# A change to a kernel

A Trainium2 kernel in raw Bass. Each change is traced through the code before it is run; then its result is given, and at the end why.

## The inputs

From the reference program:

~~~python
D_MODEL = 1024
BATCH = 1
SEQ = 512
DEPTH = 1
CHUNK = 64
QBLK = 128
MEM_LEN = 256
EPS = 1e-6
POOL_WIDTH = D_MODEL // 4
POOL_GROUPS = 4
POOL_GDIM = POOL_WIDTH // POOL_GROUPS
POOL_WINDOWS = (2, 4, 8, 16)
RWKV_WIDTH = D_MODEL // 4
RWKV_HEAD = 64
RWKV_HEADS = RWKV_WIDTH // RWKV_HEAD
D_DECAY_LORA = 64
D_AAA_LORA = 64
D_GATE_LORA = 128
RWKV_COLS = 3 * RWKV_WIDTH + D_DECAY_LORA + D_AAA_LORA + D_GATE_LORA
RWKV_SPLITS = tuple(int(i) for i in np.cumsum(
    [RWKV_WIDTH, RWKV_WIDTH, RWKV_WIDTH, D_DECAY_LORA, D_AAA_LORA]))
RWKV_GN_EPS = 64e-5
DIFF_WIDTH = D_MODEL // 2
DIFF_HEADS = 4
DIFF_VDIM = DIFF_WIDTH // DIFF_HEADS
DIFF_QK = DIFF_VDIM // 2
DIFF_COLS = 3 * DIFF_WIDTH
P_IN = POOL_WIDTH + RWKV_COLS + DIFF_COLS
XA_HEADS = 4
XA_HEAD = D_MODEL // XA_HEADS
D_FF = 2816
CONV_W = 3
F32 = jnp.float32
SGU_CHUNK = 128
SGU_GROUPS = 4
SGU_GROUP_DIM = 128
SGU_WIDTH = SGU_GROUPS * SGU_GROUP_DIM
N_HEADS = 8
HEAD_DIM = 64
IDX_HEADS = 8
IDX_DIM = 64
def setup_inputs(seed=0):
    out = dict(first_inputs(seed))
    for name, value in second_inputs(seed + 1).items():
        if name != "x":
            out[name + "_2"] = value
    for name, value in third_inputs(seed + 2).items():
        if name != "x":
            out[name + "_3"] = value
    return out
def setup_inputs(seed=0):
    import zlib
    import numpy as np
    out = dict(_drawn_inputs(seed))
    spreads = {}
    factors = {'xa_norm_g': 4.752, 'mem_norm_g': 3.297, 'xa_q_norm': 3.771, 'xa_k_norm': 4.059}
    for name, (base, spread) in spreads.items():
        noise = np.random.default_rng([zlib.crc32(name.encode()), seed]).standard_normal(out[name].shape)
        drawn = base * np.exp(spread * noise) if base else spread * noise
        out[name] = __import__('jax').numpy.asarray(drawn.astype(out[name].dtype))
    for name, factor in factors.items():
        out[name] = (out[name] * factor).astype(out[name].dtype)
    return out
~~~

## The kernel

This version passes the check below. Parts that the changes do not touch are left out, as marked.

~~~python
from contextlib import ExitStack, contextmanager
import math
import numpy as np
import concourse.bass as bass
from concourse import mybir
F32 = mybir.dt.float32
F32R = mybir.dt.float32r
ALU = mybir.AluOpType
ACT = mybir.ActivationFunctionType
AX = mybir.AxisListType.X
P = 128
D = 1024
# ... lines 13 to 22 left out
HD = 64
C3 = 88
NC3 = T3 // C3
# ... lines 26 to 32 left out
TOPK = 128
NEG = -1.0e30
# ... lines 35 to 58 left out
    ident = np.eye(P)
# ... lines 60 to 94 left out
    causal = np.where(i[None, :] <= i[:, None], 0.0, NEG)
    causal88 = np.zeros((P, 2 * C3))
    causal88[:C3, :C3] = np.where(np.arange(C3)[None, :] <= np.arange(C3)[:, None], 0.0, NEG)
    parts = {"c_square": sq, "c_levels_r": lr, "c_levels_g": lg, "c_recip_count": recip_count,
             "c_chunk_keep": chunk_keep, "c_gdn_keep": gdn_keep, "c_dist": dist, "c_cos": cos, "c_sin": sin,
             "c_causal": causal, "c_causal88": causal88}
# ... lines 101 to 135 left out
        at = slice(j * D // of, (j + 1) * D // of)
# ... lines 137 to 143 left out
        at = slice(j * D // of, (j + 1) * D // of)
# ... lines 145 to 148 left out
    def lo_upto(self, eng, n):
        while self.lo_next <= min(n, self.total - 1):
            self.split_lo(eng, self.lo_next)
            self.lo_next += 1
# ... lines 153 to 169 left out
    def __init__(self, K, ctx, steps, rows, shape, norm=None, parts=ROW_PARTS, at=None, split=0):
        self.parts, self.split = parts, split
        self.norm, self.tiles = norm, shape[0] if len(shape) > 1 else 1
        self.nc, self.slabs, self.rows, self.steps, self.n0 = K.nc, K.slabs, rows, steps, K.slabs.n
# ... lines 174 to 217 left out
    def ahead_lo(self, dve, steps):
        for i in steps:
            self.slabs.lo_upto(dve, self.n0 + min(i + 2, self.steps))
            if i + self.parts < self.steps:
                self._rows_lo(dve, i + self.parts)
# ... lines 223 to 229 left out
    nc.tensor.matmul(to, lhsT[0], rhs[0], start=start, stop=False)
    nc.tensor.matmul(to, lhsT[0], rhs[1], start=False, stop=False)
    return nc.tensor.matmul(to, lhsT[1], rhs[0], start=False, stop=stop)
def warm(K, bank, count, cols=512):
    for _ in range(count):
        K.nc.tensor.matmul(K.ps[:, bank, 0:cols], K.ident, K.sq[:, 0:cols], start=True, stop=True)
class Chain:
    def __init__(self, eng, sem):
        self.eng, self.sem, self.n = eng, sem, 0
# ... lines 239 to 242 left out
class Core:
    def __init__(self, nc, ctx, stream, total):
        self.nc, self.ctx = nc, ctx
        self.ps = ctx.enter_context(nc.psum_tensor("ps", [P, 8, 512], F32))
        self.slabs = Slabs(nc, ctx, stream, total)
# ... lines 248 to 251 left out
        self.xn = ctx.enter_context(nc.sbuf_tensor("xn", [P, KT, T3], F32))
        self.eps = ctx.enter_context(nc.sbuf_tensor("eps", [P, 7], F32))
        self.ident, self.ones, self.blk, self.rot, self.upper = (self.sq[:, n * P:(n + 1) * P] for n in range(5))
# ... lines 255 to 259 left out
        self.count, self.in_use, self.cleared = 0, [], []
    def sem(self, name):
        self.count += 1
        self.in_use.append(self.nc.alloc_semaphore(name=f"{name}_{self.count}"))
        return self.in_use[-1]
# ... lines 265 to 272 left out
        self.cleared, self.in_use = self.in_use, []
# ... lines 274 to 279 left out
    def pick(self, h, n, rows=8):
        return self.ident[0:rows, h:h + 1].to_broadcast((rows, n))
    def buf(self, ctx, name, shape, dtype=F32):
        self.count += 1
        return ctx.enter_context(self.nc.sbuf_tensor(f"{name}_{self.count}", shape, dtype))
    def next_at(self):
        return -(-self.nc.sbuf_base // WORD) * WORD
    def over(self, name, shape, at):
        return self.nc.alloc_sbuf_tensor_at(name, shape, F32R, offset=at)
    def at(self, name, shape, at):
        return self.nc.alloc_sbuf_tensor_at(name, shape, F32, offset=at)
# ... lines 291 to 295 left out
    def moving(self, ctx, name, shape, pitch=0, at=OPERAND_AT):
# ... lines 297 to 299 left out
    rows = space[:, 0:math.prod(shape[:-1]) * pitch].rearrange("p (r n) -> p r n", n=pitch)[:, :, 0:shape[-1]]
# ... lines 301 to 328 left out
    def __init__(self, K, ctx, src, dst, gain, cols, arrived=None):
        self.arrived = arrived
        self.K, self.src, self.dst, self.gain, (self.lo, self.hi) = K, src, dst, gain, cols
# ... lines 332 to 340 left out
        K, nc = self.K, self.K.nc
# ... lines 342 to 346 left out
        for rows, a, b in self.lots:
            nc.scalar.activation(self.rstd[0:rows, a:b], K.ps[0:rows, 3 + a:3 + b, 0], ACT.Sqrt, bias=K.eps_col[0:rows, :], scale=1.0 / D).then_inc(self.rooted, 1)
    def tensor(self, pe):
        K, nc = self.K, self.K.nc
# ... lines 351 to 360 left out
        K, nc = self.K, self.K.nc
# ... lines 362 to 377 left out
def norm_stage(K, src, dst, gain, cols, transfers=None):
# ... lines 379 to 396 left out
def residual_norm(K, ctx, gain, cols, arrived=None):
    return Norm(K, ctx, lambda k: K.h[:, k, :], lambda k: K.xn[:, k, :], gain, cols, arrived)
class Group:
    def __init__(self, feed, banks, first, steps, filled, filled_before=0, joint=False):
        self.feed, self.banks, self.first, self.steps, self.filled, self.joint = feed, banks, first, steps, filled, joint
        self.before = filled_before
# ... lines 403 to 435 left out
    def __init__(self, K, ctx, gain, n, scale=None, known=False, arrived=None, src=None, like=None, apart=False, at=OPERAND_AT):
        self.K, self.n, self.arrived, self.bias = K, n, arrived, K.eps_col
# ... lines 438 to 455 left out
        K = self.K
        self.gain, self.split, self.known, self.before = gain, split, known, None
# ... lines 458 to 461 left out
        self.split, self.before = True, before
# ... lines 463 to 472 left out
        self.K.nc.vector.scalar_tensor_tensor(out=self.lo[:, k], in0=self.shaped(self.src(k)), scalar=self.K.vec(self.gain, k),
                                              in1=self.hi[:, k].bitcast(F32), op0=ALU.mult, op1=ALU.subtract).then_inc(self.lo_ready, 1)
# ... lines 475 to 486 left out
        K = self.K
# ... lines 488 to 492 left out
        K = self.K
        act.wait_ge(self.summed, 1)
        for rows, a, b in self.lots:
# ... lines 496 to 498 left out
        for rows, a, b in self.lots:
            self.K.nc.vector.reciprocal(self.rstd[0:rows, a:b], self.rstd[0:rows, a:b]).then_inc(self.inverted, 1)
    def spreads(self, pe):
        K = self.K
# ... lines 503 to 508 left out
        K = self.K
# ... lines 510 to 515 left out
        self.h, self.gains, self.bias = K.h, gains, K.eps_squared
# ... lines 517 to 521 left out
        self.K.nc.vector.scalar_tensor_tensor(out=self.lo[:, k, META:T3], in0=self.h[:, k, 0:S], scalar=self.gains.both[:, k:k + 1],
                                              in1=self.hi[:, k, META:T3].bitcast(F32), op0=ALU.mult, op1=ALU.subtract).then_inc(self.lo_ready, 1)
# ... lines 524 to 549 left out
        self.K, self.ins, self.meta = K, ins, K.xn[:, :, 0:META]
# ... lines 551 to 554 left out
        K, nc = self.K, self.K.nc
# ... lines 556 to 565 left out
        self.K, self.h, self.to, self.rows, self.factor = K, K.h, K.xn, rows, factor
# ... lines 567 to 616 left out
    def __init__(self, K, rows, name, tiles, banks, behind=0, early=False, first=0):
        self.K, self.nc, self.slabs, self.rows, self.tiles, self.count = K, K.nc, K.slabs, rows, tiles, tiles + behind
        self.n = rows.n
        self.n0 = K.slabs.n
        K.slabs.n += self.count
        self.halves = [(0, self.n)] if self.n <= 512 else [(0, self.n // 2), (self.n // 2, self.n)]
        self.cut, self.first = banks, first
# ... lines 624 to 638 left out
    def product(self, pe, i, at=None, beside=None):
        slabs, rows, n = self.slabs, self.rows, self.n0 + i
        at = self.tile(i) if at is None else at
# ... lines 642 to 678 left out
        rows, slabs = self.rows, self.slabs
# ... lines 680 to 700 left out
        rows, slabs = self.rows, self.slabs
# ... lines 702 to 718 left out
    def ahead_lo(self, dve, i):
        self.slabs.lo_upto(dve, self.n0 + min(i + 3, self.count + 1))
class Ffn(Columns):
    def __init__(self, K, ctx, name, rows, ups, downs, parts=None):
# ... lines 723 to 732 left out
    def ahead_lo(self, dve, i):
        self.slabs.lo_upto(dve, self.n0 + min(i + 3, self.count))
    def tensor(self, pe):
        slabs, rows, nc = self.slabs, self.rows, self.nc
# ... lines 737 to 781 left out
    def add_residual(self, dve, cols, then=None):
# ... lines 783 to 808 left out
        self.K, self.then = K, then
# ... lines 810 to 832 left out
        K, feed, then = self.K, self.feed, self.then
# ... lines 834 to 843 left out
        self.K, self.minus_lambda, self.ins = K, minus_lambda, ins
# ... lines 845 to 867 left out
        self.K, self.u, self.y, self.ins, self.w = K, pool_u, y, ins, w
# ... lines 869 to 872 left out
        self.arrived, self.chain = K.sem("pool_arrived"), K.sem("pool_chain")
# ... lines 874 to 899 left out
        K = self.K
# ... lines 901 to 903 left out
        K = self.K
# ... lines 905 to 908 left out
def front_1_stage(K, y, pool_u, z, V, diff_qk, diff_v, dist, minus_lambda, pooled, ins):
    nc = K.nc
    POOL, QK, DV, TILES = 8, 10, 18, 22
# ... lines 912 to 924 left out
        rows = Rows(K, local, "mix_norm_g", S, arrived=K.x_arrived)
        cols = Columns(K, rows, "mix1", TILES, 6)
# ... lines 927 to 1177 left out
        self.K, self.nc, self.groups, self.sets = K, K.nc, groups, sets
# ... lines 1179 to 1182 left out
        at = flat[g * SQUARE:(g + 1) * SQUARE, n * self.per * self.unit + g * SQUARE:]
# ... lines 1184 to 1189 left out
        nc, rows = self.nc, self.groups * SQUARE
# ... lines 1191 to 1210 left out
        nc, rows = self.nc, self.groups * SQUARE
# ... lines 1212 to 1222 left out
def rwkv_chunk_stage(K, V, tok, out, ins):
    nc = K.nc
    (_, a_t, b_t, k_t, r_t, _, _) = V
    (a_tok, v_tok) = tok
    (x1, x2, rbk) = out
    rb, rk = rbk[0:CH], rbk[CH:P]
    PAIRS, LOTS = 2, 4
# ... lines 1230 to 1241 left out
        arrived, zeroed, b_zeroed, a_zeroed, unit_set, chain, a_ready, b_ready, r_ready, placed, ak_masked, rb_masked, w_filled, w_out, zh_filled, turned_h, zh_out, invh_out, dh_filled, low_out, low_ready, x_filled = (K.sem(f"rwkv_{n}") for n in (
            "masks_arrived", "blocks_zeroed", "b_zeroed", "A_zeroed", "unit_set", "chunk_chain", "a_blocks_ready", "b_blocks_ready", "r_blocks_ready",
            "inverses_placed", "ak_masked", "rb_masked", "w_filled", "w_out", "zh_filled", "turned_h", "zh_out", "invh_out", "dh_filled", "low_out", "low_ready", "x_filled"))
# ... lines 1245 to 1500 left out
def rwkv_scan_stage(K, V, tok, mats, y, memory):
# ... lines 1502 to 1505 left out
    PAIRS = 2
    with ExitStack() as local:
# ... lines 1508 to 1512 left out
        u_filled, u_ready, s_filled, s_ready, y_filled, y_out, chain, cleared = (K.sem(n) for n in (
# ... lines 1514 to 1667 left out
def head_norm_stage(K, groups, beside, jobs, tile_rows, tile_count):
# ... lines 1669 to 1679 left out
    with ExitStack() as local:
# ... lines 1681 to 1700 left out
        def take(e, n):
            src, place, t0, k = lots[n]
# ... lines 1703 to 1711 left out
        with K.stage() as block:
            @block.tensor
            def _(pe):
# ... lines 1715 to 1734 left out
                def spreads(n):
# ... lines 1736 to 1741 left out
                    for i, (a, b) in enumerate(token_tiles(n)):
                        if heads == 1:
                            value = rstd[0:b - a, n, i:i + 1].to_broadcast((b - a, P))
                        else:
                            value = pair[0:b - a, n % 2, i].rearrange("p h r -> p (h r)")
# ... lines 1747 to 1761 left out
            def _(act):
                for at in range(0, firsts[G], 2):
                    nc.scalar.activation(square[:, at, 0:sources[at].shape[-1]], sources[at], ACT.Square).then_inc(squared, 1)
                def roots(n):
                    _, _, width, times = groups[n]
                    act.wait_ge(summed, n + 1)
                    for rows, a, b in shares(n):
                        nc.scalar.activation(rstd[0:rows, n, a:b], sums_at(n, rows, a, b), ACT.Sqrt, bias=K.eps_times[times][0:rows, :], scale=times / width).then_inc(rooted, 1)
# ... lines 1770 to 1789 left out
            def _(dve):
# ... lines 1791 to 1808 left out
                for n in range(G + 2):
                    if n < G:
                        inverses(n)
                    if n >= 2:
                        applications(n - 2)
# ... lines 1814 to 1820 stand in the diff
    kmax = units[0][2]
    value_rows = value_rows or rows
    flat = K.ps[:].rearrange("p b n -> p (b n)")
    dts = (width + P - 1) // P
    drows = P if paired else min(width, P)
# ... lines 1826 to 1832 left out
    with ExitStack() as local:
        p = K.buf(local, "probs", [P, KEEP, parts, kmax * rows])
        s = K.buf(local, "scores", [P, 2, parts, kmax * rows]) if bias else None
# ... lines 1836 to 1841 stand in the diff
            lo = (u % 2) * 1024 + part * 512
            return flat[0:rows, lo:lo + n]
        def stream(sp):
            if woven:
                woven.sync(sp)
# ... lines 1847 to 1849 left out
        with K.stage() as block:
# ... lines 1851 to 1854 left out
            def _(pe):
                def score(u):
                    keys = units[u][2] * rows
                    if u >= 2:
                        pe.wait_ge(exped if bias is None else maxed, parts * (u - 1))
# ... lines 1860 to 1889 left out
                def values(u):
# ... lines 1891 to 1894 left out
                    for d in range(dts):
                        for t in range(kt):
                            last = nc.tensor.matmul(K.ps[0:drows, 6 + u % 2, d * rows:(d + 1) * rows], value(h, t, d), pT[0:value_rows, u % depth, t, :], start=t == 0, stop=t == kt - 1)
# ... lines 1898 to 1903 stand in the diff
                        woven.tensor(pe, n)
            @block.vector
            def _(dve):
                link = Chain(dve, chain)
                def maxima(u):
                    keys = units[u][2] * rows
# ... lines 1910 to 1949 left out
            def _(act):
# ... lines 1951 to 1959 left out
                def turned_out(u):
                    kt = units[u][2]
                    act.wait_ge(turned, u + 1)
                    if u >= depth:
                        act.wait_ge(o_filled, (u - depth) // 2 + 1 if paired else u - 1)
# ... lines 1965 to 1968 left out
                def out_pair(u):
                    m = u // 2
                    if u % 2:
                        act.wait_ge(o_filled, m + 1)
                        nc.scalar.activation(place(units[u], 0), K.ps[0:P, 6 + m % 2, 0:rows], ACT.Copy).then_inc(o_out, 1)
                def out(u):
                    act.wait_ge(o_filled, u + 1)
# ... lines 1976 to 1981 stand in the diff
                    turn(n, EXP, exps)
                    turn(n, TURN_OUT, turned_out)
                    turn(n, OUT, out_pair if paired else out)
                    if woven:
                        woven.scalar(act, n)
            @block.gpsimd
# ... lines 1988 to 1993 stand in the diff
                    pp = p[0:rows, u % KEEP]
                    inv = stat[0:rows, u % KEEP, 0, 3:4]
                    if parts == 1:
                        nc.gpsimd.tensor_scalar(pp[:, 0, 0:keys], pp[:, 0, 0:keys], inv, None, ALU.mult).then_inc(p_ready, 1)
                    else:
                        nc.gpsimd.tensor_scalar(factors[0:rows, u % KEEP, :], K.ident[0:rows, 0:rows], inv, None, ALU.mult).then_inc(spread, 1)
def mixer_1(K, y, ins):
    nc = K.nc
    with ExitStack() as mix:
        z = K.buf(mix, "rwkv_z", [P, 8, 1 + S])
        with ExitStack() as rec:
# ... lines 2005 to 2008 left out
            with ExitStack() as early:
# ... lines 2010 to 2012 left out
                minus_lambda = K.buf(early, "minus_lambda", [P, 1])
# ... lines 2014 to 2016 left out
                with ExitStack() as att:
                    biases = K.buf(att, "diff_bias", [P, 4, S])
                    units = [(h, i, i + 1) for h in range(4) for i in range(4)]
# ... lines 2020 to 2022 left out
                    def scores(unit, part, lo, hi, to):
# ... lines 2024 to 2026 left out
                    attention_stage(K, units, P, scores, lambda h, t, d: diff_v[:, t, h * P:(h + 1) * P],
                                    lambda unit, d: y[:, 4 + unit[0], unit[1] * P:(unit[1] + 1) * P],
                                    bias=lambda unit: biases[:, unit[0], (3 - unit[1]) * P:4 * P],
# ... lines 2030 to 2049 left out
def cross_front_stage(K, rows, q, k, y):
    nc = K.nc
    TILES = KT
    LANES = {2: [("k", 0)], 3: [("k", 1)], 4: [("q", 0)], 5: [("q", 1), ("k", 2)], 6: [("q", 2), ("k", 3)], 7: [("q", 3)]}
    line = [lane for i in sorted(LANES) for lane in LANES[i]]
    place = {lane: n for n, lane in enumerate(line)}
    with ExitStack() as local:
# ... lines 2057 to 2063 left out
        def width(lane):
# ... lines 2065 to 2067 left out
        with K.stage() as block:
# ... lines 2069 to 2096 left out
            def _(act):
# ... lines 2098 to 2104 left out
                def square_root(lane):
# ... lines 2106 to 2110 left out
                    nc.scalar.activation(root[:, n % 2, 0:width(lane)], K.ps[:, 6 + n % 2, 0:width(lane)], ACT.Sqrt,
                                         bias=K.eps_times[times], scale=times / (4 * HD)).then_inc(rooted, 1)
# ... lines 2113 to 2147 left out
def cross_attention(K, rows, o, k, v, ins):
    nc = K.nc
    with ExitStack() as xa:
        q = K.buf(xa, "xa_q", [P, KT, S])
        cross_front_stage(K, rows, q, k, o)
        def scores(unit, part, lo, hi, to):
# ... lines 2154 to 2160 left out
def conv_ffn_1(K, rows, y, then):
    nc = K.nc
    with ExitStack() as local:
# ... lines 2164 to 2170 left out
        conv, gelu, chain, multiplied = (K.sem(n) for n in ("conv_done", "gelu_done", "conv_chain", "ffn_multiplied"))
# ... lines 2172 to 2284 left out
def front_2_stage(K, sgu, rows, u, vg, q, v, k, k_odd, qi, ki, wi, scores, spare, ins):
# ... lines 2286 to 2300 left out
    place = {lane: n for n, lane in enumerate(line)}
    table, part, relu = spare[:, 0:2, :], spare[:, 2:4, :], spare[:, 4:6, :]
    wide_w = spare[:, 6, :]
    with ExitStack() as local:
        cols = Columns(K, rows, "front2", SLABS, 6)
        causal = K.buf(local, "causal", [P, P])
# ... lines 2307 to 2505 left out
def gates_select_stage(K, rows, gate, scores, mask, spare, ins):
    nc = K.nc
    TILES, ROUNDS, SHORT = 16, TOPK // 8, 6
    above, equal, work = spare[:, 0, :], spare[:, 1, :], spare[:, 2, :]
    with ExitStack() as local:
        cols = Columns(K, rows, "gates2", TILES, 8)
        causal = K.buf(local, "causal", [P, P])
# ... lines 2513 to 2516 left out
        arrived, chain = K.sem("causal_arrived"), K.sem("select_chain")
        with K.stage() as block:
            @block.sync
            def _(sp):
                sp.dma_start(causal[:], ins["c_causal"]).then_inc(arrived, 16)
                cols.sync(sp)
            @block.tensor
            def _(pe):
                for i in range(TILES):
                    if i >= cols.turns:
                        pe.wait_ge(drained, i - cols.turns + 1)
                    cols.product(pe, i)
            @block.gpsimd
# ... lines 2530 to 2536 stand in the diff
                for i in range(TILES):
                    cols.ahead_hi(act, i)
# ... lines 2539 to 2570 left out
class WovenMerge:
    BANKS, FIRST, SLABS, KS = (1, 3), 4, 4, 4
    def __init__(self, K, room, x, gate, merged):
        self.K, self.x, self.gate, self.merged = K, x, gate, merged
        self.n0 = K.slabs.n
        K.slabs.n += self.SLABS
        self.hi, self.lo = room.hi[:, 0:self.KS], room.lo[:, 0:self.KS]
        self.hi_ready, self.lo_ready, self.filled, self.drained = (
# ... lines 2579 to 2584 stand in the diff
        if not 0 <= m < KT:
            return
        slab, odd = self.n0 + m // 2, m % 2
# ... lines 2588 to 2612 left out
    def vector(self, dve, n):
        if n < self.KS:
            dve.wait_ge(self.hi_ready, n + 1)
            self.K.nc.vector.tensor_tensor(self.lo[:, n], self.x[:, n, :], self.hi[:, n].bitcast(F32), ALU.subtract).then_inc(self.lo_ready, 1)
# ... lines 2617 to 2661 left out
class Network2:
    TILES = FF2 // P
# ... lines 2664 to 2710 left out
    def gpsimd(self, pool):
        self.ffn.rows.add(pool)
def block_2_mixer(K, rows, y, ins):
    with ExitStack() as mix:
# ... lines 2715 to 2720 left out
        with ExitStack() as att:
            mask = K.buf(att, "dsa_mask", [P, 4, S])
            with ExitStack() as front:
                vg = K.buf(front, "sgu_v", [P, 4, S])
                ki = K.buf(front, "index_k", [P, 2, S])
                scores = {i: K.buf(front, "index_score", [P, (i + 1) * P]) for i in range(1, 4)}
# ... lines 2727 to 2734 left out
            attention_stage(K, [(h, i, i + 1) for h in range(8) for i in range(4)], P, part_scores,
                            lambda h, t, d: v[:, t, h * HD:(h + 1) * HD],
                            lambda unit, d: yb[:, unit[0] // 2, unit[1] * P:(unit[1] + 1) * P],
                            bias=lambda unit: mask[:, unit[1], 0:unit[2] * P], paired=True, depth=3,
                            woven=WovenMerge(K, rows, u, gate, lambda m: K.xn[:, m, 0:S]))
        merge_stage(K, yb, gate, lambda m: K.xn[:, m, 0:S])
FOX_HEADS = 8
GDN_HEADS = 8
QUAD = 4
# ... lines 2744 to 2801 left out
def mix_in_3_stage(K, network, fq, fk, fv, gin, wide_heads, causal, scale, factor, ins):
    nc = K.nc
    TILES, GDN, FV, FQ, FK = 25, 1, 13, 17, 21
# ... lines 2805 to 2808 left out
    with ExitStack() as local:
# ... lines 2810 to 2817 left out
        cleared = K.sem("heads_cleared")
# ... lines 2819 to 3021 left out
def gate_3_stage(K, rows, yf, yg, gates, merge_rows):
    nc = K.nc
    Z, TILES = 4, 20
# ... lines 3025 to 3115 left out
def gdn_rates_stage(K, wide_heads, q, q0, tok, last_decay, k_wide, zeroed, keys, values, rooms, ins):
    nc = K.nc
    heads = wide_heads[0:8]
    k_tok = k_wide[0:C3]
# ... lines 3120 to 3122 left out
    with ExitStack() as local:
        turned, turned_out, spread, chain, q_filled, q_out, last_in, picked, cleared, tiles_turned, tiles_out = (K.sem(n) for n in (
# ... lines 3125 to 3132 left out
        with K.stage() as block:
# ... lines 3134 to 3138 left out
            def _(pe):
# ... lines 3140 to 3158 left out
                for n in range(SPREADS):
# ... lines 3160 to 3162 left out
                    nc.tensor.matmul(K.ps[:, 2 + n % 2, 0:hi - lo], pair[:, i, :], wide_heads[:, 3, lo:hi], start=True, stop=True).then_inc(q_filled, 1)
# ... lines 3164 to 3167 left out
            def _(dve):
                link = Chain(dve, chain)
                nc.vector.tensor_copy(last_sum[:], wide_heads[:, 2, :].rearrange("h (c i) -> h c i", i=C3)[:, :, C3 - 1]).then_inc(last_in, 1)
# ... lines 3171 to 3176 left out
                nc.vector.tensor_tensor(tok[:, 3], sums, tok[:, 1], ALU.subtract).then_inc(turned_out, 1)
                for n in range(SPREADS):
                    i, (lo, hi) = n // 2, HALVES[n % 2]
                    dve.wait_ge(q_filled, n + 1)
                    nc.vector.tensor_tensor(q0[:, i, lo:hi], K.ps[:, 2 + n % 2, 0:hi - lo], q[:, i, lo:hi], ALU.mult).then_inc(q_out, 1)
            @block.scalar
            def _(act):
                heads_of = pair[:].rearrange("p i (o x) -> p (i o) x", x=HD)
                nc.scalar.activation(heads_of, K.ident[:, 0:8].unsqueeze(2).to_broadcast((P, 8, HD)), ACT.Copy).then_inc(picked, 1)
                def take(n):
                    _, to, _, count, key = lots[n]
                    act.wait_ge(tiles_turned, n + 1)
                    if key:
                        act.wait_ge(cleared, 1)
# ... lines 3191 to 3200 left out
            def _(pool):
                nc.gpsimd.memset(k_wide[HD:P], 0.0).then_inc(cleared, 1)
# ... lines 3203 to 3206 left out
                nc.gpsimd.memset(rooms.amat[0:HD, UNITS * C3:], 0.0).then_inc(starts_cleared, 1)
                pool.wait_ge(starts_cleared, 2)
                nc.gpsimd.memset(rooms.inverse[:], 0.0).then_inc(starts_cleared, 1)
# ... lines 3210 to 3212 left out
class GateRows:
# ... lines 3214 to 3225 left out
    def split_lo(self, k):
        return self.K.nc.vector.scalar_tensor_tensor(out=self.lo[k], in0=self.src(k), scalar=self.K.vec(self.gain, k),
                                                     in1=self.hi[k].bitcast(F32), op0=ALU.mult, op1=ALU.subtract)
LOTS = 2 * NC3
# ... lines 3230 to 3239 stand in the diff
        self.rhs = [K.at(f"gdn_beta_{name}", [P, 2, QUAD, HD], rows_at + 3 * wide + n * rhs) for n, name in enumerate(("v", "k"))]
        self.invT = K.at("gdn_invT", [P, UNITS * C3 + 8], inputs_at)
# ... lines 3242 to 3248 stand in the diff
    (amask, prod, inv), (bv, bk) = rooms.wides, rooms.rhs
    SH = [C3, QUAD, C3]
    SIDES = (slice(0, UNITS), slice(HD, HD + UNITS))
    TURNED = HD + UNITS
    PLACES = 2
    with ExitStack() as local:
        chain = K.sem("gdn_chain")
        (sums_filled, keys_filled, queries_filled, subtracted, absolute, exped, weighted, a_ready, attn_ready, attn_masked, inverse_cleared, taken, lower_in, lower_cleared,
         turning_cleared, solved, turning_in, turned_back, placed_dve, placed_act) = (K.sem(f"gdn_{n}") for n in (
# ... lines 3258 to 3268 left out
        def units(t, n, rows=slice(0, C3)):
# ... lines 3270 to 3304 left out
        with K.stage() as block:
            @block.tensor
            def _(pe):
# ... lines 3308 to 3374 left out
                pe.wait_ge(a_ready, LOTS)
                for g in range(GROUPS):
                    pe.wait_ge(attn_ready, LOTS if g == GROUPS - 1 else LOTS - 2)
                    rows = slice(g * SQUARE, (g + 1) * SQUARE)
                    for c in range(BASE):
                        for e in range(2):
                            last = nc.tensor.transpose(taken_bank(g, e)[:, c, :], columns(g, e, c), K.ident[rows, rows])
                    last.then_inc(taken, 1)
                warm(K, 7, 11)
                pe.wait_ge(turning_in, 2)
                for j in range(BASE):
                    b, r = divmod(j, 4)
# ... lines 3387 to 3392 stand in the diff
                link = Chain(dve, chain)
                def weigh(n):
                    dve.wait_ge(weighted, n + 1)
                    dve.wait_ge(keys_filled, n + 1)
                    at = units(amat, n)
                    nc.vector.scalar_tensor_tensor(out=at, in0=keys_bank(n), scalar=-1.0, in1=at, op0=ALU.mult, op1=ALU.mult).then_inc(a_ready, 1)
                    dve.wait_ge(queries_filled, n + 1)
                    nc.vector.tensor_tensor(own(attnT, n), queries_bank(n), own(attnT, n), ALU.mult).then_inc(attn_ready, 1)
                nc.vector.memset(lower[:], 0.0).then_inc(lower_cleared, 1)
                def subtract(n):
                    dve.wait_ge(sums_filled, n + 1)
# ... lines 3404 to 3413 stand in the diff
                    nc.vector.tensor_copy(lower[SIDES[1], g], taken_bank(g, 1)[:, :, BASE:SQUARE]).then_inc(lower_in, 1)
                dve.wait_ge(lower_in, 2 * GROUPS)
# ... lines 3416 to 3426 left out
                nc.vector.tensor_copy(turning[SIDES[1], :, :, 1, :].rearrange("p r g s -> p g s r"), inverse[SIDES[1]]).then_inc(turning_in, 1)
# ... lines 3428 to 3433 left out
                def step(n, l, second):
                    if second:
                        r, m = n % SPREAD, n // SPREAD
                        dve.wait_ge(d_filled[r], 3 * m + l + 1)
                        if l == TOP:
                            dve.wait_ge(placed_act, 3 if n >= LOTS // 2 else 2)
                            dve.wait_ge(placed_dve, 3)
                        lo = UP[l] if l else 0
# ... lines 3442 to 3448 stand in the diff
                for n in range(LOTS):
                    act.wait_ge(subtracted, n + 1)
                    nc.scalar.activation(own(attnT, n), own(attnT, n), ACT.Abs).then_inc(absolute, 1)
                    act.wait_ge(absolute, n + 1)
                    nc.scalar.activation(own(attnT, n), own(attnT, n), ACT.Exp, scale=-1.0).then_inc(exped, 1)
# ... lines 3454 to 3457 left out
                act.wait_ge(queries_filled, LOTS)
                nc.scalar.activation(invT[:], K.ident[:, 0:1].to_broadcast((P, UNITS * C3 + 8)), ACT.Copy, scale=0.0).then_inc(inverse_cleared, 1)
                act.wait_ge(solved, 1)
                act.wait_ge(turning_cleared, 1)
                nc.scalar.activation(turning[SIDES[0], :, :, 0, :].rearrange("p r g s -> p g s r"), inverse[SIDES[0]], ACT.Copy).then_inc(turning_in, 1)
# ... lines 3463 to 3473 left out
                def result(n):
# ... lines 3475 to 3477 left out
                    nc.scalar.activation(own(value, n), K.ps[0:C3, 2 * r, 0:QUAD * HD].rearrange("p (i j) -> p i j", j=HD), ACT.Copy).then_inc(x_out[r], 1)
# ... lines 3479 to 3482 left out
            def _(pool):
                def top(n):
# ... lines 3485 to 3488 left out
                    nc.gpsimd.tensor_tensor(amask[0:C3, r], units(amat, n), masks[:, 0:1, :].to_broadcast(SH), ALU.mult).then_inc(masked[r], 1)
                nc.gpsimd.memset(turning[:], 0.0).then_inc(turning_cleared, 1)
                pool.wait_ge(turning_cleared, 1)
                for n in range(LOTS):
                    pool.wait_ge(exped, n + 1)
# ... lines 3494 to 3499 stand in the diff
                    keys, values = (own(t.rearrange("p c (h i) -> p c h i", i=HD), n) for t in (k_tok, v_tok[:]))
                    nc.gpsimd.tensor_tensor(bv[0:C3, n % 2], values, over(0, n, HD), ALU.mult)
                    nc.gpsimd.tensor_tensor(bk[0:C3, n % 2], keys, over(2, n, HD), ALU.mult).then_inc(rhs_ready, 1)
                    pool.wait_ge(rhs_ready, n + 1)
                    nc.gpsimd.tensor_tensor(keys, keys, over(3, n, HD), ALU.mult)
                    if n + SPREAD < LOTS:
# ... lines 3506 to 3521 stand in the diff
            return K.ps[0:rows, b, 0:QUAD * i].rearrange("p (h i) -> p h i", i=i)
        with K.stage() as block:
            @block.tensor
            def _(pe):
                def outputs(c, pairs_of):
                    for i in range(*pairs_of):
                        to = pairs(P, 4 + c % 2, C3)[:, i, :]
                        nc.tensor.matmul(to, state[:, c % 2, i, :], q0[:, i, c * C3:(c + 1) * C3], start=True, stop=False)
                        for o in range(2):
# ... lines 3531 to 3538 stand in the diff
                        pe.wait_ge(s_ready, 2 * c)
                    for i in range(QUAD):
                        last = nc.tensor.matmul(pairs(C3, c % 2, P)[:, i, :], kcdT[:, c, i, :], s[:, i, :], start=True, stop=True)
                    last.then_inc(v_filled, 1)
                    if c:
                        outputs(c - 1, (QUAD // 2, QUAD))
                    pe.wait_ge(v_ready, c + 1)
                    for i in range(QUAD):
                        last = nc.tensor.matmul(pairs(P, 2 + c % 2, P)[:, i, :], k_tail[:, c, i * P:(i + 1) * P],
                                                vn[:, c % 2, 2 * i:2 * i + 2, :].rearrange("p o v -> p (o v)"), start=True, stop=True)
                    last.then_inc(s_filled, 1)
                    if c >= 2:
                        pe.wait_ge(y_out, c - 1)
                    outputs(c, (0, QUAD // 2))
                outputs(NC3 - 1, (QUAD // 2, QUAD))
# ... lines 3554 to 3562 stand in the diff
                        dve.wait_ge(y_filled, c - 1)
                    grid = K.ps[0:C3, c % 2, 0:H * HD].rearrange("p (h i) -> p h i", i=HD)
                    nc.vector.scalar_tensor_tensor(out=vn[0:C3, c % 2], in0=grid, scalar=-1.0, in1=value[:, c], op0=ALU.mult, op1=ALU.add).then_inc(v_ready, 1)
                    for o in range(2):
                        link(nc.vector.tensor_tensor(kept[half[o]], state[half[o], c % 2, :, half[o]], last_decay[half[o], :, c:c + 1].to_broadcast((HD, QUAD, HD)), ALU.mult))
                    dve.wait_ge(s_filled, c + 1)
                    if c:
                        dve.wait_ge(y_filled, c)
                    for o in range(2):
                        nc.vector.tensor_tensor(state[half[o], (c + 1) % 2, :, half[o]], pairs(P, 2 + c % 2, P)[half[o], :, half[o]], kept[half[o]], ALU.add).then_inc(s_ready, 1)
# ... lines 3573 to 3575 left out
                    dve.wait_ge(s_ready, 2 * (c + 1))
            @block.scalar
            def _(act):
                for c in range(NC3):
                    for k in range(KT * c // NC3, KT * (c + 1) // NC3):
                        gate_rows.split_hi(k).then_inc(hi_ready, 1)
                    act.wait_ge(y_filled, c + 1)
                    nc.scalar.activation(y[:, :, c * C3:(c + 1) * C3], pairs(P, 4 + c % 2, C3), ACT.Copy).then_inc(y_out, 1)
# ... lines 3584 to 3703 left out
    def gpsimd(self, pool):
        nc = self.K.nc
        for m in range(1, KT - 2):
            pool.wait_ge(self.squared, m + 1)
            if m > 1:
                pool.wait_ge(self.added, m - 1)
            nc.gpsimd.tensor_tensor(self.total, self.square[:, 0] if m == 1 else self.total, self.square[:, m], ALU.add).then_inc(self.added, 1)
        pool.wait_ge(self.kept, 1)
        pool.wait_ge(self.gained_ready, KT)
        for m in self.OTHERS:
            nc.gpsimd.tensor_tensor(self.gained(m), self.gained(m), self.scale, ALU.mult).then_inc(self.normed_too, 1)
# ... lines 3715 to 3744 left out
def conv_ffn_3(K, rows, out):
    nc = K.nc
    with ExitStack() as local:
# ... lines 3748 to 3754 left out
        conv, silu, chain, multiplied = (K.sem(n) for n in ("conv3_done", "silu_done", "conv3_chain", "ffn3_multiplied"))
# ... lines 3756 to 3811 left out
def block_3(K, ins, out):
    with ExitStack() as mix:
# ... lines 3814 to 3818 left out
        wide_heads = K.buf(mix, "head_rates", [P, 4, T3])
# ... lines 3820 to 3822 left out
        gin = K.buf(mix, "gdn_in", [P, 12, 3 + T3])
        yg = gin[:, 0:4, 3:3 + T3]
        gate_lo_at = K.next_at()
        K.buf(mix, "gate_rows_room", [P, T3])
        with ExitStack() as fox:
            scale = K.buf(fox, "branch3_scale", [P, T3])
            causal = K.buf(fox, "causal88", [C3, C3])
            fk = K.buf(fox, "fox_k", [P, FOX_HEADS, T3])
            fv = K.buf(fox, "fox_v", [P, NC3, 512])
            mix_in_3_stage(K, network, fq, fk, fv, gin, wide_heads, causal, scale[:], factor[:], ins)
            K.h, K.xn = normed, fq
            def scores(unit, part, lo, hi, to):
                h, i, _ = unit
                return K.nc.tensor.matmul(to, fq[:, h, i * C3:(i + 1) * C3], fk[:, h, lo:hi], start=True, stop=True)
# ... lines 3837 to 3843 stand in the diff
            last_decay = K.buf(gdn, "gdn_last_decay", [P, QUAD, NC3])
            wide_k = K.buf(gdn, "gdn_k_tok", [P, NC3, 512])
# ... lines 3846 to 3851 stand in the diff
            with ExitStack() as early:
                rooms = ChunkRooms(K, early, fq_at, gin_at, heads_at)
# ... lines 3854 to 3861 stand in the diff
        merge_3_stage(K, yf, yg, gates, merge_rows, lambda m: K.xn[:, m, :])
    with ExitStack() as span:
# ... lines 3864 to 3929 left out
def paired(w, cols):
# ... lines 3931 to 3958 left out
~~~

## The check

Each version is built for the chip and then run in the instruction-level simulator with its race detector on. The run must end, and the outputs must be finite and agree with the reference within bounds. A version can fail by a data race, a semaphore race, a deadlock, NaN or inf, wrong values, a read of memory that it has not written, or a refusal by the build. The simulator fills memory that was never written with NaN and refuses most reads of bytes that still belong to an earlier tile.

## Change 1, to the kernel above

~~~diff
--- before.py
+++ after.py
@@ -1814,7 +1814,7 @@
                     for m in lots_at(n):
                         if m % 2:
                             take_odd(dve, m)
-def attention_stage(K, units, rows, scores, value, place, bias=None, diagonal=None, parts=1, minus_lambda=None, width=HD, value_rows=None, first=None, woven=None, paired=False, depth=2):
+def attention_stage(K, units, rows, scores, value, place, bias=None, diagonal=None, parts=1, ramp=False, minus_lambda=None, width=HD, value_rows=None, first=None, woven=None, paired=False, depth=2):
     nc = K.nc
     U = len(units)
     units = sorted(units, key=lambda unit: -unit[2])
@@ -1836,6 +1836,7 @@
         pT = K.buf(local, "probsT", [P, depth, kmax, rows])
         stat = K.buf(local, "softmax_stats", [P, KEEP, parts, 4])
         factors = K.buf(local, "softmax_factors", [P, KEEP, rows]) if parts == 2 else None
+        started = K.buf(local, "softmax_started", [P, 1])[:] if ramp else None
         padded, spread, scored, maxed, exped, inverted, p_ready, turned, pT_out, o_filled, o_out, chain = (K.sem(n) for n in (
             "att_padded", "factors_spread", "scored", "maxed", "exped", "inverted", "p_ready", "p_turned", "pT_out", "o_filled", "o_out", "att_chain"))
         def bank(u, part, n):
@@ -1898,6 +1899,8 @@
                     last.then_inc(o_filled, 1)
                 for n in range(U + VALUE):
                     turn(n, 0, score)
+                    if ramp and n == 1:
+                        warm(K, 7, 1)
                     turn(n, VALUE, value_pair if paired else values)
                     turn(n, TURN, transposes)
                     if woven:
@@ -1976,6 +1979,8 @@
                     for d in range(dts):
                         ins = nc.scalar.activation(place(units[u], d), K.ps[0:drows, 6 + u % 2, d * rows:(d + 1) * rows], ACT.Copy)
                     ins.then_inc(o_out, 1)
+                if ramp:
+                    nc.scalar.activation(started, K.ident[:, 0:1], ACT.Exp)
                 if value_rows > rows:
                     act.wait_ge(padded, 1)
                 for n in range(U + OUT):
@@ -1988,6 +1993,8 @@
             def _(pool):
                 if value_rows > rows:
                     nc.gpsimd.memset(pT[HD:value_rows], 0.0).then_inc(padded, 1)
+                if woven:
+                    woven.gpsimd(pool)
                 for u in range(U):
                     keys = units[u][2] * rows
                     pool.wait_ge(inverted, parts * u + 1)
@@ -2530,7 +2537,7 @@
             def _(pool):
                 cols.start_lo(pool)
                 for i in range(TILES):
-                    cols.ahead_lo(pool, i)
+                    K.slabs.lo_upto(pool, cols.n0 + min(i + 3, TILES))
             @block.scalar
             def _(act):
                 cols.start_hi(act)
@@ -2579,6 +2586,8 @@
             K.sem(f"merge_{n}") for n in ("rows_hi_ready", "rows_lo_ready", "tile_filled", "tile_drained"))
     def sync(self, sp):
         self.K.slabs.refill(sp, self.n0 + 1, self.SLABS)
+    def gpsimd(self, pool):
+        self.K.slabs.lo_upto(pool, self.n0 + 1)
     def tensor(self, pe, n):
         K, slabs = self.K, self.K.slabs
         m, k = divmod(n - self.FIRST, self.KS)
@@ -3230,10 +3239,12 @@
 UNITS, GROUPS, SPREAD = QUAD * LOTS, 3, 3
 class ChunkRooms:
     def __init__(self, K, ctx, rows_at, inputs_at, heads_at):
-        self.masks = K.buf(ctx, "gdn_masks", [C3, 2, C3])
+        self.values_at = K.next_at()
         self.inverse = K.buf(ctx, "gdn_inverses", [P, GROUPS, BASE, BASE])
         self.pick_at = K.next_at()
         K.buf(ctx, "gdn_pick_room", [P, QUAD * P + 8])
+        self.new_values = K.at("gdn_new_values_room", [P, 2, GDN_HEADS, HD], self.values_at)
+        self.masks = K.buf(ctx, "gdn_masks", [C3, 2, C3])
         self.amat = K.buf(ctx, "gdn_A", [P, UNITS * C3 + 8])
         wide, rhs = 4 * SPREAD * QUAD * C3, 4 * 2 * QUAD * HD
         self.wides = [K.at(f"gdn_{name}", [P, SPREAD, QUAD, C3], rows_at + n * wide) for n, name in enumerate(("A_level", "prod", "inv"))]
@@ -3242,7 +3253,7 @@
         self.turning = K.at("gdn_turning", [P, BASE, GROUPS, 2, BASE], inputs_at + 4 * 8 * (3 + T3))
         self.lower = K.at("gdn_lower", [P, GROUPS, BASE, BASE], heads_at)
         self.part = K.at("gdn_lower_part", [P, GROUPS, BASE * BASE // 4], heads_at + 4 * GROUPS * BASE * BASE)
-def gdn_chunk_stage(K, gin, wide_heads, tok, k_tok, v_tok, out, rooms):
+def gdn_chunk_stage(K, gin, wide_heads, tok, k_tok, v_tok, out, rooms, state):
     nc = K.nc
     (kcdT, value, attnT) = out
     masks, amat, invT, inverse, lower, part, turning = rooms.masks, rooms.amat, rooms.invT, rooms.inverse, rooms.lower, rooms.part, rooms.turning
@@ -3387,6 +3398,7 @@
                     last = nc.tensor.transpose(K.ps[0:GROUPS * SQUARE, 4 + b, r * P:r * P + TURNED],
                                                turning[0:TURNED, j].rearrange("p g e s -> p (g e s)"), K.ident[0:TURNED, 0:TURNED])
                 last.then_inc(turned_back, 1)
+                warm(K, 0, 2)
                 run(step, result)
             @block.vector
             def _(dve):
@@ -3404,10 +3416,12 @@
                     nc.vector.tensor_tensor(own(attnT, n), sums_bank(n), over(1, n, C3), ALU.subtract).then_inc(subtracted, 1)
                 for n in range(2):
                     subtract(n)
-                for n in range(LOTS):
-                    if n + 2 < LOTS:
-                        subtract(n + 2)
-                    weigh(n)
+                for c in range(NC3):
+                    if c < NC3 - 1:
+                        for n in (2 * c + 2, 2 * c + 3):
+                            subtract(n)
+                    for n in (2 * c, 2 * c + 1):
+                        weigh(n)
                 dve.wait_ge(lower_cleared, 1)
                 for g in range(GROUPS):
                     dve.wait_ge(taken, g + 1)
@@ -3442,7 +3456,9 @@
                         at = units(invT, n, slice(0, UP[l]))[:, :, lo:lo + WIDTH[l]]
                         nc.vector.tensor_tensor(at, bank(2 * r, UP[l], WIDTH[l]), at, ALU.add).then_inc(d_added[r], 1)
                 def result(n):
-                    pass
+                    if n == 3:
+                        dve.wait_ge(turning_in, 2)
+                        nc.vector.memset(rooms.new_values[HD:P], 0.0)
                 run(step, result)
             @block.scalar
             def _(act):
@@ -3494,6 +3510,7 @@
                     nc.gpsimd.tensor_tensor(units(amat, n), own(attnT, n), over(0, n, C3), ALU.mult).then_inc(weighted, 1)
                 for n in range(SPREAD):
                     top(n)
+                nc.gpsimd.memset(state[:], 0.0)
                 for n in range(LOTS):
                     if n >= 2:
                         pool.wait_ge(x_filled[(n - 2) % SPREAD], 2 * ((n - 2) // SPREAD) + 2)
@@ -3506,16 +3523,17 @@
                         top(n + SPREAD)
                     pool.wait_ge(attn_ready, n + 1)
                     nc.gpsimd.tensor_tensor(own(attnT, n), own(attnT, n), masks[:, 1:2, :].to_broadcast(SH), ALU.mult)
-def gdn_scan_stage(K, mats, k_tail, q0, last_decay, y, gate_rows):
+def gdn_scan_stage(K, mats, k_tail, q0, last_decay, y, gate_rows, state, rooms):
     nc = K.nc
     (kcdT, value, attnT) = mats
     H = GDN_HEADS
     with ExitStack() as local:
-        state = K.buf(local, "gdn_state", [P, 2, QUAD, P])
+        assert K.next_at() == rooms.values_at
+        K.buf(local, "gdn_new_values", [P, 2, H, HD])
+        vn = rooms.new_values
         kept = K.buf(local, "gdn_kept", [P, QUAD, HD])
-        vn = K.buf(local, "gdn_new_values", [P, 2, H, HD])
-        cleared, v_filled, v_ready, s_filled, s_ready, y_filled, y_out, chain = (K.sem(n) for n in (
-            "gdn_cleared", "gdn_v_filled", "gdn_v_ready", "gdn_s_filled", "gdn_s_ready", "gdn_y_filled", "gdn_y_out", "gdn_scan_chain"))
+        v_filled, v_ready, s_filled, s_ready, y_filled, y_out, chain = (K.sem(n) for n in (
+            "gdn_v_filled", "gdn_v_ready", "gdn_s_filled", "gdn_s_ready", "gdn_y_filled", "gdn_y_out", "gdn_scan_chain"))
         hi_ready = K.sem("gate_rows_hi_ready")
         half = [slice(o * HD, (o + 1) * HD) for o in range(2)]
         def pairs(rows, b, i):
@@ -3531,8 +3549,6 @@
                             last = nc.tensor.matmul(to[half[o]], vn[:, c % 2, 2 * i + o, :], attnT[:, c, 2 * i + o, :], start=False, stop=True)
                     if pairs_of[1] == QUAD:
                         last.then_inc(y_filled, 1)
-                warm(K, 6, 2)
-                pe.wait_ge(cleared, 2)
                 for c in range(NC3):
                     s = state[:, c % 2]
                     if c:
@@ -3554,9 +3570,6 @@
             @block.vector
             def _(dve):
                 link = Chain(dve, chain)
-                nc.vector.memset(state[:], 0.0).then_inc(cleared, 1)
-                nc.vector.memset(vn[HD:P], 0.0).then_inc(cleared, 1)
-                dve.wait_ge(cleared, 2)
                 for c in range(NC3):
                     dve.wait_ge(v_filled, c + 1)
                     if c >= 2:
@@ -3837,7 +3850,7 @@
             attention_stage(K, [(h, i, i + 1) for h in range(FOX_HEADS) for i in range(NC3)], C3, scores,
                             lambda h, t, d: fv[:, t, h * HD:(h + 1) * HD],
                             lambda unit, d: yf[:, unit[0] // 2, unit[1] * C3:(unit[1] + 1) * C3],
-                            diagonal=causal[:], value_rows=P, paired=True, depth=4)
+                            diagonal=causal[:], value_rows=P, ramp=True, paired=True, depth=4)
         with ExitStack() as gdn:
             q0 = K.buf(gdn, "gdn_q0", [P, 4, T3])
             tok = K.buf(gdn, "gdn_tok_rates", [C3, 4, NC3, 8])
@@ -3846,6 +3859,7 @@
             k_tok, v_tok = wide_k[0:C3], K.buf(gdn, "gdn_v_tok", [C3, NC3, 512])
             kcdT = K.buf(gdn, "gdn_kcdT", [P, NC3, QUAD, C3])
             attnT = K.buf(gdn, "gdn_attnT", [P, NC3, GDN_HEADS, C3])
+            state = K.buf(gdn, "gdn_state", [P, 2, QUAD, P])
             value = v_tok[:].rearrange("p c (h i) -> p c h i", i=HD)
             lo_at = [gin_at + 4 * 8 * (3 + T3) + 4 * T3 * t for t in range(4)] + [heads_at + 4 * T3 * t for t in (0, 1, 3)] + [gate_lo_at]
             rows = GateRows(K, fq_at, lo_at, factor[:, FROM:T3], "norm_mix_w_3")
@@ -3854,8 +3868,8 @@
                 gdn_rates_stage(K, wide_heads, gin[:, 0:4, 3:3 + T3], q0, tok, last_decay, wide_k, (attnT,),
                                 gin[:, 4:8, 3:3 + T3], (gin[:, 8:12, 3:3 + T3], v_tok), rooms, ins)
                 mats = (kcdT, value, attnT)
-                gdn_chunk_stage(K, gin, wide_heads, tok, k_tok, v_tok, mats, rooms)
-            gdn_scan_stage(K, mats, wide_k, q0, last_decay, yg, rows)
+                gdn_chunk_stage(K, gin, wide_heads, tok, k_tok, v_tok, mats, rooms, state)
+            gdn_scan_stage(K, mats, wide_k, q0, last_decay, yg, rows, state, rooms)
         gates = K.buf(mix, "branch3_gates", [P, 16, T3])
         merge_rows = K.moving(mix, "rows", [ROW_PARTS, 2, 2, TAIL // 2], HALF)
         gate_3_stage(K, rows, yf, yg, gates, merge_rows)
~~~

### Trace

1. Hunks in order.
- `attention_stage` gains `ramp`; buffer `started` [P,1].
- PE: `warm(K, 7, 1)` at n == 1 when `ramp`; PSUM bank 7.
- ACT: an Exp of `K.ident[:, 0:1]` into `started`.
- Pool: `woven.gpsimd(pool)` before the unit loop.
- `gates_select_stage`: `lo_upto` limit becomes `n0 + min(i + 3, TILES)`, formerly `min(i + 3, count + 1)`.
- `WovenMerge.gpsimd`: `lo_upto(pool, n0 + 1)`.
- `ChunkRooms`: `masks` moves behind the pick room; `new_values` is aliased at `values_at` over `inverse` and the pick room.
- Chunk stage: `state` argument; `warm(K, 0, 2)` on bank 0; subtract/weigh regrouped; DVE `memset(new_values[HD:P])`; Pool `memset(state)`.
- Scan stage: `vn = rooms.new_values`; `cleared`, `warm(K, 6, 2)` and both memsets removed.
- `block_3`: `ramp=True`; `state` allocated in `gdn`.

2. Does `warm(K, 7, 1)` collide on bank 7 in the attention stage? Scores use `flat` at `(u % 2) * 1024 + part * 512`, banks 0 to 3. Paired outputs use `6 + m % 2`, so bank 7 first holds pair m = 1, and ACT reads it only after `act.wait_ge(o_filled, m + 1)` with value 2. At n = 1 no value pair has been issued for m = 1. The Trainium skill, TensorE: Matmul & The Clock Gate, states that matmuls start and end in program order, so the warm write ends before the matmul that raises `o_filled`. The transposes' bank is in lines left out. Nothing printed conflicts.

3. The Exp into `started` reads `K.ident`, a constant set earlier, and `started` has no reader and one writer. Both operands are fp32 in SBUF, legal for ScalarE.

4. The slab move. With `count = TILES = 16`, the old limit reached n0 + 17 (i = 14: min(17, 17)); the new one stops at n0 + 16 (i = 13, 14, 15). Which stage splits slab n0 + 17 now? The gates stage leaves `slabs.n = n0 + 16`, and if no stage between takes slabs, WovenMerge's n0 is that value. Then `lo_upto(pool, n0 + 1)` splits exactly the dropped slab, gates n0 + 17. `lo_next` makes the split happen once in either case. The arrival of that slab was issued as before, since `refill(sp, self.n0 + 1, ...)` is unchanged. The waits inside `split_lo` are left out. The counts agree.

5. subtract/weigh order. T3 = 528, NC3 = 6, LOTS = 12. Old order: s0 s1 s2 w0 s3 w1 s4 w2 ... New order: s0 s1 s2 s3 w0 w1 s4 s5 w2 w3 ... s10 s11 w8 w9 w10 w11. All 12 of each are issued; c = 5 skips the subtracts. The one new demand is that `sums_filled` reach n + 4 before weigh(n) for even n, for example 4 before w0. Could PE withhold sums lot 3 until `a_ready` or `attn_ready` reaches 1? The PE lines 3308 to 3374 are left out. ACT waits on `subtracted` and Pool on `exped`, then raises `weighted`; earlier subtracts only meet these sooner. No cycle appears among the printed lines.

6. `warm(K, 0, 2)` writes bank 0, columns 0 to 511, all partitions. Earlier readers of bank 0 could be `subtract`, `weigh` and the `taken_bank` copies, all on DVE. PE issues the warm after `pe.wait_ge(turning_in, 2)`. One of those increments is DVE's copy from `inverse[SIDES[1]]`, which follows `dve.wait_ge(lower_in, 2 * GROUPS)`, so the `lower` copies have completed, and PE itself waited on `a_ready` = 12 and `attn_ready` = 12. The ACT increment comes after `solved`. The transposes just before write banks `4 + b`, not bank 0. Later use of bank `2 * r` = 0 in `step` is a PE matmul behind the warm, and the DVE reader waits on `d_filled`. Bank 0 is free at that point.

7. The alias in bytes. `new_values` is 2 × 8 × 64 × 4 = 4096 bytes per partition. `inverse` is GROUPS × BASE × BASE × 4; with UNITS = 48, SQUARE is left out, but `BASE:SQUARE` and 88 = 8 × 11 suggest BASE = 11 would give 1452 bytes, BASE = 16 gives 3072. The pick room is (512 + 8) × 4 = 2080 bytes. With 3072 the total is 5152 and the alias ends inside the pick room. With 1452 the total is 3532 and the alias would reach 564 bytes further, into `masks`.

8. Which BASE holds? The stage takes `GROUPS * SQUARE` = 3 × SQUARE partitions, with `K.ident[rows, rows]` starting at `g * SQUARE` as a PE operand, and `taken_bank(g, 1)[:, :, BASE:SQUARE]` fills a BASE-wide row, so SQUARE = 2 × BASE. Start partitions on 0/32/64 give SQUARE = 32, BASE = 16, and `turning` rearranged "(g e s)" has 3 × 2 × 16 = 96 columns, matching `0:GROUPS * SQUARE`. So `inverse` is 3072 bytes and the alias covers it plus 1024 bytes of the pick room; `masks` and `amat` are untouched.

9. Is the memset on partitions 64 to 127 ordered after the readers of those bytes? `inverse[SIDES[1]]` (partitions 64 to 111) is read by the DVE copy that raises `turning_in`; `dve.wait_ge(turning_in, 2)` precedes the memset and covers both copies. The Pool `memset(rooms.inverse[:])` and the `pair` use of the pick room lie in the rates stage, before a stage boundary. Other readers of `inverse` after `turning_in` are not printed; placement reads come from the `turned_back` banks. `result(3)` occurs once for n in 0 to 11.

10. The Pool `memset(state[:])` has no semaphore. Its neighbours touch `amask` and `bv`/`bk`; `state` is a fresh buffer in `gdn` with no other access in this stage. Removed with the scan block: `pe.wait_ge(cleared, 2)` and `dve.wait_ge(cleared, 2)`. Ordering now rests on the stage boundary. The body of `K.stage` is left out; the printed unsignalled last Pool write to `attnT`, read by PE in the scan stage, shows that the boundary is what carries such writes.

11. Names at the first read. `vn[HD:P]` is written under `gdn_new_values_room` and read under the same tensor; `gdn_new_values` only reserves space and is never accessed. `vn[0:C3]` is written by DVE before `v_ready`; rows 88 to 127 hold the zeros. `state` is written and read under one name. The assert holds: `values_at` is taken first in `early`, and the scan allocates first after `early` closes, with `state` allocated before both.

12. Space: `state` adds 4096 bytes during the rates and chunk stages; the total cannot be formed from the printed lines.

13. Weighing. No printed line yields a certain fault. The possible ones, in order met: an SBUF overflow at build, the moved slab split, a PE cycle from the regrouped subtracts, bank 0 under the warm. The riskiest new access is the memset over `inverse`, closed by `dve.wait_ge(turning_in, 2)`. The forecast is that the version passes.

Verdict before the run: it passes the check (chance of passing: 66 in 100).

### Result

The version passed the check.

## Why change 1 passed

A near version read memory that it had not written, or went out of bounds:

~~~text
RuntimeError: Attempt to read data for sbuf tensor gdn_new_values_573 (id: 188) accessed memory that's potentially conflicting with
  - gdn_new_values_room_18635 (line 290, 
~~~

From that version to this one:

~~~diff
--- before.py
+++ after.py
@@ -3524,11 +3524,12 @@
                     pool.wait_ge(attn_ready, n + 1)
                     nc.gpsimd.tensor_tensor(own(attnT, n), own(attnT, n), masks[:, 1:2, :].to_broadcast(SH), ALU.mult)
-def gdn_scan_stage(K, mats, k_tail, q0, last_decay, y, gate_rows, state, values_at):
+def gdn_scan_stage(K, mats, k_tail, q0, last_decay, y, gate_rows, state, rooms):
     nc = K.nc
     (kcdT, value, attnT) = mats
     H = GDN_HEADS
     with ExitStack() as local:
-        assert K.next_at() == values_at
-        vn = K.buf(local, "gdn_new_values", [P, 2, H, HD])
+        assert K.next_at() == rooms.values_at
+        K.buf(local, "gdn_new_values", [P, 2, H, HD])
+        vn = rooms.new_values
         kept = K.buf(local, "gdn_kept", [P, QUAD, HD])
         v_filled, v_ready, s_filled, s_ready, y_filled, y_out, chain = (K.sem(n) for n in (
@@ -3869,5 +3870,5 @@
                 mats = (kcdT, value, attnT)
                 gdn_chunk_stage(K, gin, wide_heads, tok, k_tok, v_tok, mats, rooms, state)
-            gdn_scan_stage(K, mats, wide_k, q0, last_decay, yg, rows, state, rooms.values_at)
+            gdn_scan_stage(K, mats, wide_k, q0, last_decay, yg, rows, state, rooms)
         gates = K.buf(mix, "branch3_gates", [P, 16, T3])
         merge_rows = K.moving(mix, "rows", [ROW_PARTS, 2, 2, TAIL // 2], HALF)
~~~

The exposed place is the zeroing of `vn[HD:P]`, moved out of the scan stage into the chunk stage as `nc.vector.memset(rooms.new_values[HD:P], 0.0)`. That write goes through the alias `gdn_new_values_room`, placed by `K.at` at `values_at`. In the scan stage DVE writes only `vn[0:C3, c % 2]`, partitions 0 to 87, while the matmuls read `vn[:, c % 2, ...]` on all 128 partitions, so partitions 88 to 127 come from the memset alone.

The near version read them through a new tensor, `vn = K.buf(local, "gdn_new_values", [P, 2, H, HD])`, at the same address. Its message names that pair: a read of `gdn_new_values_573` conflicting with `gdn_new_values_room_18635`. The reading instruction is not named; it is likely a scan matmul on `vn`. The rule comes from the check and the message: the simulator refuses most reads of bytes that still belong to another tensor, even where addresses match.

This version keeps `K.buf(local, "gdn_new_values", ...)` only to reserve the 4096 bytes and sets `vn = rooms.new_values`, so writer and reader share one tensor. The earlier kernel was protected by `memset(vn[HD:P], 0.0)` under the scan tensor's own name. On the chip, equal addresses would likely have held the zeros in both versions (not run).

The trace in hindsight. Step 11 decided it: `vn[HD:P]` is written and read under `gdn_new_values_room`. Step 7 misstates "88 = 8 × 11 suggest BASE = 11"; step 8 corrects it to 16, inferred because SQUARE and BASE are left out. Steps 2, 4, 5, 6, 9 and 10 rested on left-out lines: the transposes' bank, `split_lo`, the PE sums loop, the bank functions, other readers of `inverse`, and `K.stage`. T3 = 528 in step 5 was inferred, and its demand of n + 4 holds only for even n up to 8, since LOTS is 12. Step 6 is wrong that the `taken_bank` copies are all on DVE: the printed DVE loop raises `lower_in` once per group, so the other half of `2 * GROUPS` comes from another engine in left-out lines, likely ACT; the wait on `lower_in` covers those copies too. The pass settles, for the simulator, the SBUF space, the moved slab split, the regrouped subtracts, both warm-ups and the unsignalled memsets. Step 13 named the memset's ordering as riskiest; the near version failed on the tensor name.

To carry over. When an initialising memset moves to an earlier stage through an alias placed with `K.at`, check that the later stage reads those bytes through that same tensor, above all the partitions no later instruction rewrites; an assert on equal addresses does not satisfy the simulator.
